# A change to a kernel

A Trainium2 kernel in raw Bass. Each change is traced through the code before it is run; then its result is given, and at the end why.

## The inputs

From the reference program:

~~~python
D_MODEL = 1024
BATCH = 1
SEQ = 256
DEPTH = 1
HEAD_DIM = 64
A_HEADS = 8
DIL_PATTERNS = ((128, 1), (512, 4), (2048, 16))
DIL_BLOCK = 128
B_HEADS = 8
B_KV_HEADS = 2
B_GROUP = B_HEADS // B_KV_HEADS
CMP_LEN = 32
CMP_STRIDE = 16
CMP_HIDDEN = 128
SEL_BLOCK = 64
SEL_TOPN = 16
SEL_Q_CHUNK = 64
CMP_OVERLAP = (1.0, 2.0, 2.0, 2.0, 1.0)
WIN_LEN = 512
WIN_BLOCK = 128
N_BRANCH = 3
REL_BUCKETS = 32
REL_MAX_DIST = 2048
N_HEADS_TOTAL = A_HEADS + B_HEADS
FFN_HIDDEN = ((-(-8 * D_MODEL // 3)) + 255) // 256 * 256
RMS_EPS = 1e-6
A_WIDTH = A_HEADS * HEAD_DIM
B_WIDTH = B_HEADS * HEAD_DIM
KV_WIDTH = B_KV_HEADS * HEAD_DIM
GATE_WIDTH = B_HEADS * N_BRANCH
IN_SPLITS = (A_WIDTH, A_WIDTH, A_WIDTH, B_WIDTH, KV_WIDTH, KV_WIDTH, KV_WIDTH, KV_WIDTH, KV_WIDTH, KV_WIDTH, GATE_WIDTH)
IN_WIDTH = sum(IN_SPLITS)
SCALE = HEAD_DIM ** -0.5
DEPTH_2 = 2
GRID_W = 64
CTX_LEN = 256
ATT_HEADS = 8
ATT_HEAD_DIM = 64
ATT_QK_DIM = ATT_HEADS * 2 * ATT_HEAD_DIM
Q_BLOCK = 128
def setup_inputs(seed=0):
    out = dict(first_inputs(seed))
    for name, value in second_inputs(seed + 1).items():
        if name != "x":
            out[name + "_2"] = value
    return out
def setup_inputs(seed=0):
    import zlib
    import numpy as np
    out = dict(_drawn_inputs(seed))
    spreads = {}
    factors = {'norm1_g': 6.628,
     'rel_bias': 3.438,
     'cmp_k_b1': 8.0,
     'cmp_v_b1': 8.0,
     'norm2_g': 3.781,
     'norm_f_g': 2.703,
     'norm_mix_g_2': 3.022,
     'conv_b_2': 8.0,
     'ssd_d_2': 8.0,
     'ssd_norm_g_2': 5.019,
     'lambda_q1_2': 3.237,
     'lambda_k1_2': 8.0,
     'lambda_q2_2': 6.235,
     'lambda_k2_2': 7.09,
     'attn_subln_g_2': 6.591}
    for name, (base, spread) in spreads.items():
        noise = np.random.default_rng([zlib.crc32(name.encode()), seed]).standard_normal(out[name].shape)
        drawn = base * np.exp(spread * noise) if base else spread * noise
        out[name] = jnp.asarray(drawn.astype(out[name].dtype))
    for name, factor in factors.items():
        out[name] = (out[name] * factor).astype(out[name].dtype)
    return out
~~~

## The kernel

This version passes the check below. Parts that the changes do not touch are left out, as marked.

~~~python
import math
from contextlib import ExitStack
import numpy as np
import concourse.bass as bass
from concourse import mybir
S = 256
T = 512
D = 1024
P = 128
KC = D // P
HD = 64
NEG = -1.0e30
# ... lines 13 to 41 left out
for _l in range(2):
    GEMMS |= {f"wout2{_l}": 8, f"f1{_l}": 32, f"f2{_l}": 8}
BARRIERS = {"wout1": 3}
SEGMENTS = {"wout1": 1, "down1": 2, "wout20": 2, "f20": 2, "wout21": 1, "f21": 0}
ALONE = {"down1": 2, "wout20": 2, "f20": 2, "wout21": 2, "f21": 2}
NORMS = {"wout1": 0, "down1": 1, "wout20": 2, "f20": 3, "wout21": 4, "f21": 5}
MID = {("ffn1", 8): (0, 2), ("down1", 2): (0, 4), ("wout20", 0): (0, 8), ("f10", 2): (1, 0), ("f10", 5): (1, 2),
       ("f10", 6): (1, 4), ("wout21", 0): (1, 8)}
def parts_of(pair):
    return [(pair[0], pair[1] + k, j) for k in range(2) for j in range(4)]
BESIDE = {}
for _ph, _steps, _parts in (("ffn1", range(1, 17, 2), parts_of((0, 2))), ("ffn1", (17, 19, 21), parts_of((0, 4))[:3]),
                            ("down1", range(5), parts_of((0, 4))[3:]), ("merge0", range(8), parts_of((0, 8))),
                            ("f10", range(24), parts_of((1, 0)) + parts_of((1, 2)) + parts_of((1, 4))),
                            ("merge1", range(8), parts_of((1, 8)))):
    for _s, _part in zip(_steps, _parts):
        BESIDE[_ph, _s] = _part
SUMMED = sorted(MID.values())
def conditions(pair):
    return 1 if pair[0] == 1 and pair[1] >= 4 else 2
GAP = {"wout1": (0, 0), "down1": (0, 6), "wout20": (0, 10), "f20": (1, 6), "wout21": (1, 10)}
QUICK = []
QUICK += [("fu", 0, 0)] + [(x, n, 0) for n in range(1, FC1 // 2) for x in ("fg", "fu")]
DOWN = len(QUICK)
QUICK += [("down1", n, b) for n in range(4) for b in range(3)]
MERGE, WOUT, F1, F2, END = [], [], [], [], []
for _l in range(2):
    MERGE.append(len(QUICK))
    QUICK += [(f"{x}{_l}", p, b) for p in range(4) for x in ("ga", "gs", "so", "ao") if p or x in ("so", "ao")
              for b in range(1 + (x == "so"))]
    WOUT.append(len(QUICK))
    QUICK += [(f"wout2{_l}", n, 0) for n in range(1, 4)]
    F1.append(len(QUICK))
    QUICK += [(f"f1{_l}", n, 0) for n in range(1, 16)]
    F2.append(len(QUICK))
    QUICK += [(f"f2{_l}", n, b) for n in range(4) for b in range(4)]
    END.append(len(QUICK) - 1)
UNGATED = -1
LAST_BLOCK = {"so0": 1, "so1": 1, "down1": 2, "f20": 3, "f21": 3}
def layer_of(j):
    return int(j >= MERGE[1])
def quick_keys(j):
    ph, n, b = QUICK[j]
    if ph in ("f20", "f21"):
        pair = [(ph, n, 4 * k + b) for k in range(2)]
    elif ph == "down1":
        pair = [(ph, n, 3 * k + b) for k in range(2)]
    elif ph in ("fg", "fu"):
        pair = [("ffn1", n, 2 * k + (ph == "fu")) for k in range(2)]
    elif ph[:2] in ("f1", "wo"):
        pair = [(ph, n // 2, 2 * (n % 2) + k) for k in range(2)]
    else:
        pair = [("merge", layer_of(j), 2 * n + k, ph[:2] + str(b) * (ph[:2] == "so")) for k in range(2)]
    return pair + [(ph + "sums", n, b, k) for k in range(2)]
def quick_first(j):
    return QUICK[j][2] == 0
def quick_last(j):
    return QUICK[j][2] == LAST_BLOCK.get(QUICK[j][0], 0)
def quick_group(j):
    return sum(quick_first(i) for i in range(j + 1)) - 1
GROUPS = quick_group(len(QUICK) - 1) + 1
def quick_banks(g):
    ph, n, _ = next(QUICK[j] for j in range(len(QUICK)) if quick_group(j) == g)
    if ph == "f21":
        return [4, 5, 5, 7]
    if ph[:2] == "wo":
        start = 4 * (n - 1)
    elif ph[:2] in ("fg", "fu"):
        start = 4 * (2 * n + (ph == "fu") - 1) + 2
    elif ph[:2] == "f1":
        start = 4 * (n - 1) + 2
    elif ph in ("down1", "f20"):
        start = 4 * n + 2
    else:
        start = 4 * (g - quick_group(MERGE[int(ph[2])])) + 2
    return [2 + (start + k) % 6 for k in range(4)]
def quick_half(j):
    return S if MERGE[0] <= j < MERGE[1] else P
def quick_depth(j):
    return 3 if QUICK[j][0] == "down1" and QUICK[j][2] == 2 else 4
# ... lines 122 to 128 stand in the diff
    bank = quick_banks(g)[k]
    for earlier in range(g - 1, -1, -1):
        if bank in quick_banks(earlier):
            return 3 * earlier + max(n for b, n in zip(quick_banks(earlier), (1, 1, 2, 3)) if b == bank)
    return 0
def tokens_of(j):
    ph, n, b = QUICK[j]
    of = {"ga0": "xn0", "gs0": "xn0", "ga1": "xn1", "gs1": "xn1", "fu": "fg"}.get(ph, ph)
    return of, n if ph in ("ga0", "gs0", "so0", "ao0") else 0, b
TOKEN_SUMS = []
for _j in range(len(QUICK)):
    if tokens_of(_j) not in [_job[:3] for _job in TOKEN_SUMS]:
        TOKEN_SUMS.append((*tokens_of(_j), _j))
def sums_job(j):
    return [job[:3] for job in TOKEN_SUMS].index(tokens_of(j))
def sums_again(k):
    of, n, b, _ = TOKEN_SUMS[k]
    return any(job[0] == of and job[2] == b for job in TOKEN_SUMS[:k])
def sums_before(k):
    return sum(3 if sums_again(i) else 4 for i in range(k))
FWD = [2, 3, 0, 1]
BWD = [3, 2, 1, 0]
FRONT = ("x0", "x1", "B", "C", "z0", "z1")
def early_z(l, g):
    return l == 0 and g > 0
def front_order(l, g):
    return (0, 1, 4, 2, 3, 5) if early_z(l, g) else range(6)
YORDER = ([2, 3, 0, 1], [0, 1])
JOBS = ["A0", "B0", "A1", "B1", "A2", "B2", "B3", "A3"]
STEPS = [("A0",), ("C",)]
for _j in JOBS[1:]:
    STEPS += [(_j,)] if _j[0] == "A" else [(_j, 1), (_j, 0)]
FIRST = ("A0q", "A0k", "A0v", "pos")
FILL = {0: (("c0", "c1"), ("B01", "par0", "B23", "mlp", "Bk", "hid", "Bv", "cmp")),
        1: (("A1q",), ()), 2: ((), ("A1k",)), 3: (("A1v",), ("h0",)), 4: (("A2q",), ()), 5: (("A2k",), ()), 6: (("A2v",), ("h1",)),
        7: (("h2", "h3"), ("par1",)), 8: (("A3q",), ("h4",)), 9: (("A3k",), ("h5",)), 10: (("A3v",), ("h6",)),
        11: (("h7", "par2"), ("par3", "par4", "par5"))}
EARLY = {12: (8, 4), 13: (4, 6), 14: (4, 0)}
PIECES = list(FIRST) + [x for k in sorted(FILL) for part in FILL[k] for x in part]
LAST_OF = {"A0k": "A0q", "A1k": "A1q", "A2k": "A2q", "A3k": "A3q"}
WIDE = {"A0v": ((0, 1024, P), (P, 2816, 24)), "C": ((0, 2048, S),), "BQ0": ((0, 1536, S),), "BQ1": ((0, 1792, S),),
        "BS": ((0, 2304, S),), "BV": ((0, 2560, S),)}
MIXER = ["A0q", "A0k"] + list(WIDE) + [f"A{_i}{_t}" for _i in (1, 2, 3) for _t in "qkv"]
def state_parts(l):
    parts = []
    for i, ch in enumerate(YORDER[l]):
        for d, order in enumerate((FWD, BWD)):
            if order.index(ch):
                parts.append((i, d, order.index(ch)))
    return parts
def t5_buckets(dist):
    large = 16 + (np.log(np.maximum(dist, 1).astype(np.float32) / np.float32(16))
                  / math.log(2048 / 16) * 16).astype(np.int32)
    return np.where(dist < 16, dist, np.minimum(large, 31))
def constants():
    c = np.zeros((P, C_END), np.float32)
    p = np.arange(P)
    c[:, C_ID:C_ID + P] = np.eye(P)
    c[:, C_UP:C_UP + P] = p[:, None] <= p[None]
    c[:, C_LO:C_LO + P] = p[:, None] >= p[None]
    c[:, C_ONE:C_ONE + P] = 1.0
    inv = np.float32(10000.0) ** (-np.arange(16, dtype=np.float32) / 16)
    t = np.arange(S)
    ang = np.concatenate([(t // 64).astype(np.float32)[:, None] * inv, (t % 64).astype(np.float32)[:, None] * inv], 1)
    c[:, C_COS:C_COS + S] = np.cos(ang).T[p % 32]
    c[:, C_SIN:C_SIN + S] = np.sin(ang).T[p % 32] * np.where(p % 64 < 32, 1.0, -1.0)[:, None]
    for qt in range(2):
        ends = np.arange(15) * 16 + 31
        c[:, C_CMP + 15 * qt:C_CMP + 15 * qt + 15] = np.where(ends[None] <= (p + 128 * qt)[:, None], 0.0, NEG)
    for m in range(4):
        c[m::32, C_SEL + m] = 1.0
    c[:, C_STK:C_STK + 32] = p[:, None] % 32 == np.arange(32)[None]
    dist = np.arange(LINE) - 127
    hot = (t5_buckets(np.maximum(dist, 0))[None] == np.arange(32)[:, None]).astype(np.float32)
    times = (dist <= 128).astype(int) + (dist % 4 == 0) + (dist % 16 == 0)
    dilated = np.where((dist >= 0) & (times > 0), np.log(np.maximum(times, 1)), NEG)
    causal = np.where(dist >= 0, 0.0, NEG)
    lines = np.concatenate([np.tile(dilated, (8, 1)), np.tile(causal, (8, 1))]).astype(np.float32)
    return {"const": c, "onehot": hot, "lines": lines}
def span(at, n):
# ... lines 209 to 211 left out
def weight_tiles(a):
# ... lines 213 to 262 left out
    for l in range(2):
# ... lines 264 to 279 left out
        for j in range(MERGE[l], F1[l]):
# ... lines 281 to 295 left out
        for i in range(8):
            for t in range(4):
                col((f"f1{l}", i, t), m1, (4 * i + t) * P)
                beside(f"f1{l}", 4 * i + t)
                if t % 2 and i + t > 1:
                    tiles += [(key, []) for key in quick_keys(F1[l] + 2 * i + t // 2 - 1)[2:]]
# ... lines 302 to 310 left out
def build(nc, a, out):
# ... lines 312 to 324 left out
    with ctx:
# ... lines 326 to 451 left out
        q_s, q_v, q_t, q_p1, q_p2, q_p7, q_rel = (
            sem(f"quick_{x}") for x in ("weights_summed", "weights_summed_by_vector", "tokens_summed", "first_kept", "second", "seventh", "read"))
# ... lines 454 to 496 left out
        def quarters(k):
# ... lines 498 to 505 left out
            else:
                n = k - sums_job(MERGE[0])
# ... lines 508 to 567 left out
        def _(pool):
# ... lines 569 to 630 left out
            for j in range(MERGE[0]):
                weights(j)
            pool.drain()
            for l in range(2):
# ... lines 635 to 684 left out
                for j in range(MERGE[l], END[l] + 1):
                    weights(j)
                    if j == MERGE[0] + 5:
# ... lines 688 to 697 left out
        def _(act):
# ... lines 699 to 885 left out
            for l in range(2):
# ... lines 887 to 1066 left out
                for j in range(MERGE[l], WOUT[l]):
# ... lines 1068 to 1083 left out
                for n in range(1, 16):
                    j = F1[l] + n - 1
# ... lines 1086 to 1104 left out
        def _(pe):
# ... lines 1106 to 1436 left out
            def quick(j):
# ... lines 1438 to 1455 left out
                if g == quick_group(MERGE[l]):
                    pe.wait_ge(m_sig, 16 * l + 2)
                if g == quick_group(MERGE[l]) + 1:
# ... lines 1459 to 1463 left out
                if j == F1[l] + 1:
# ... lines 1465 to 1477 left out
                if j == F1[l]:
# ... lines 1479 to 1483 left out
                if g == quick_group(MERGE[l]):
# ... lines 1485 to 1490 left out
                if j in (F1[l] - 1, END[l], MERGE[0] - 1):
# ... lines 1492 to 1501 left out
            for j in range(MERGE[0]):
# ... lines 1503 to 1509 left out
            for l in range(2):
# ... lines 1511 to 1797 left out
                for j in range(MERGE[l], WOUT[l]):
# ... lines 1799 to 1811 left out
                for j in range(WOUT[l], F1[l]):
# ... lines 1813 to 1825 left out
                for j in range(F1[l], END[l] + 1):
# ... lines 1827 to 1838 left out
        def _(dve):
# ... lines 1840 to 2161 left out
            def weights_summed(j):
                if not by_vector(j):
                    return
                wa, wb, w1, w2 = quick_weights(dve, j)
                K = quick_depth(j)
                V.tensor_tensor(w1[:, 0:K, :], wb[:, 0:K, :], wb[:, K:2 * K, :], ALU.add)
                dve.drain()
                V.tensor_tensor(wb[:, 0:K, :], wa[:, 0:K, :], wb[:, 0:K, :], ALU.subtract)
                V.tensor_tensor(w1[:, 4:4 + K, :], w1[:, 0:K, :], wa[:, 0:K, :], ALU.subtract)
                dve.drain()
                V.tensor_tensor(w2[:, 0:K, :], wa[:, K:2 * K, :], w1[:, 4:4 + K, :], ALU.subtract).then_inc(q_v, 1)
            residual("wout1", 2, 4, S, None)
            normed("wout1", S, lambda c, m: prm("norm2_g", k=c))
            weights_summed(0)
# ... lines 2176 to 2183 left out
            for j in range(DOWN):
                ph, i, _ = QUICK[j]
                weights_summed(j + 1)
# ... lines 2187 to 2200 left out
            for j in range(DOWN, MERGE[0]):
                ph, n, b = QUICK[j]
                if j + 1 < MERGE[0]:
                    weights_summed(j + 1)
# ... lines 2205 to 2214 left out
            for l in range(2):
# ... lines 2216 to 2346 left out
                    dve.drain()
                    carried(g, 1)
                    if more:
                        masked(g, 1)
                        conv(g + 1, 1)
                    dve.drain()
                    carried(g, 2)
                    if l == 0:
                        masked(g, 2)
                        masked(g, 3)
                    elif not more:
                        masked(g, 1)
                    if more:
                        conv(g + 1, 2)
                        conv(g + 1, 3)
                    if not more:
                        rope(0)
                    R("skip", 2 * g + 2)
                    R("gated", 2 * g + 2)
                    for t in range(2):
                        R("ychunk", n_ch * (g + 1))
                        y = yz[:, 2 * g + t, 0:nt]
                        V.tensor_tensor(y, y, PS[2 + t][:, 0:nt], ALU.add)
                    dve.drain()
                    for t in range(2):
                        y = yz[:, 2 * g + t, 0:nt]
                        V.tensor_tensor(y, y, zs[:, g % 2, t, 0:nt], ALU.mult).then_inc(ssd["y1"], 1)
                dve.wait_ge(cs_out, 16 * (l + 1))
                name = f"att{l}"
                nq = nt // P
                us = units[name]
                job0 = sums_job(MERGE[l])
                first_token_sums = tokens_summed(job0)
                def out_of(s):
                    h, qt = us[s][0:2]
                    dve.wait_ge(u_pv["att"], 32 * l + s + 1)
                    V.tensor_scalar(otm[:, qt, h, :], PS[7][:, qt * P:(qt + 1) * P], cola[:, s % 4, 4:5], None, ALU.mult)\
                        .then_inc(u_out["att"], 1)
                for s, (h, qt, k0, nk) in enumerate(us):
                    c = cola[:, s % 4, :]
                    dve.wait_ge(u_sc["att"], 32 * l + s + 1)
                    V.tensor_reduce(c[:, 0:2], PSA[:, 2 * (s % 2):2 * (s % 2) + 2, 0:nk], AX.X, ALU.max, negate=True)\
                        .then_inc(u_mx["att"], 1)
                    if h < 7 and qt == nq - 1 and l == 0:
                        rope(h + 1)
                    dve.wait_ge(u_ex["att"], 64 * l + 2 * s + 2)
                    V.reciprocal(c[:, 4:6], c[:, 2:4])
                    dve.drain()
                    V.scalar_tensor_tensor(out=c[:, 6:7], in0=c[:, 2:3], scalar=c[:, 5:6], in1=small[:, 20 + l:21 + l],
                                           op0=ALU.mult, op1=ALU.mult)
                    dve.drain()
                    V.scalar_tensor_tensor(out=Pa[:, s % 2, 0, 0:nk], in0=Pa[:, s % 2, 1, 0:nk], scalar=c[:, 6:7],
                                           in1=Pa[:, s % 2, 0, 0:nk], op0=ALU.mult, op1=ALU.add).then_inc(u_pn["att"], 1)
                    if s == 0:
                        dve.wait_ge(ssd_sum, l + 1)
                        V.tensor_scalar(ssq[:, 0:nt], PS[6][:, 0:nt], 1.0 / DI, EPS, ALU.mult, ALU.add).then_inc(ssd_ms, 1)
                    if h < 7 and qt == nq - 1 and l == 1:
                        rope(h + 1)
                    if s:
                        out_of(s - 1)
                    if (10 if l else 20) <= s < (14 if l else 24):
                        next(first_token_sums, None)
                out_of(len(us) - 1)
                dve.wait_ge(o_sq, 32 * l + len(us))
                V.tensor_scalar(oss[:, 0:nq, :], oss[:, 0:nq, :], 1.0 / P, EPS, ALU.mult, ALU.add).then_inc(o_ms, 1)
                dve.wait_ge(o_rt, l + 1)
                V.reciprocal(oss[:, 0:nq, :], oss[:, 0:nq, :])
                dve.drain()
                for qt in range(nq):
                    V.tensor_tensor(otm[:, qt, :, :], otm[:, qt, :, :], oss[:, qt, :].unsqueeze(2).to_broadcast([P, 8, P]),
                                    ALU.mult).then_inc(o_nm, 1)
                for qt in range(nq):
                    for half in range(2):
                        dve.wait_ge(o_tr, 8 * l + 2 * qt + half + 1)
                        V.tensor_scalar(attT[:, 4 * half:4 * half + 4, qt * P:(qt + 1) * P],
                                        PS[2 * (qt % 2) + half][:, :].rearrange("p (h q) -> p h q", h=4),
                                        small[:, 24 + l:25 + l], None, ALU.mult).then_inc(o_kept, 1)
                dve.wait_ge(ssd_rt, l + 1)
                V.reciprocal(ssq[:, 0:nt], ssq[:, 0:nt])
                dve.drain()
                for k in (1, 2):
# ... lines 2428 to 2434 stand in the diff
                        sums(f"merge{l}", 2 * p)
                    if ph[:2] == "ao":
                        sums(f"merge{l}", 2 * p + 1)
                    k = sums_job(j) + 1
# ... lines 2439 to 2444 stand in the diff
                        gate = kept7[1][:, 0:2 * nt]
                        dve.wait_ge(m_sig, 16 * l + 4 * p + 4)
                        V.tensor_tensor(gate.rearrange("p (a n) -> p a n", a=2), gate.rearrange("p (a n) -> p a n", a=2),
                                        ssq[:, 0:nt].unsqueeze(1).to_broadcast([P, 2, nt]), ALU.mult)
                        dve.drain()
                        V.tensor_tensor(pair, pair, gate, ALU.mult)
                    if ph[:2] == "ao":
                        dve.drain()
                        V.tensor_tensor(kept_at(j), kept_at(j), kept7[0][:, 0:2 * nt], ALU.mult)
                        dve.drain()
                        V.tensor_tensor(pair, pair, kept_at(j), ALU.add).then_inc(m_free, 2)
                k = sums_job(WOUT[l])
                dve.drain()
                last_sums_of_wout = tokens_summed(k)
                for _ in range(3):
                    next(last_sums_of_wout)
                wout = f"wout2{l}"
                if l == 0:
                    dve.wait_ge(h_ready, 1)
                for t in range(2):
                    made(dve, (wout, 0, t))
                    if t:
                        for _ in last_sums_of_wout:
                            pass
                    for m, lo, hi in segments(nt):
                        last = gained(t, m, PS[6 + t][:, lo:hi], 16, S, l)
                    last.then_inc(g_free, 1)
                for j in range(WOUT[l], F1[l]):
                    n = QUICK[j][1]
                    if j + 1 < F1[l]:
                        weights_summed(j + 1)
                    summed(wout, 2 * n - 2, nt)
                    summed(wout, 2 * n - 1, nt)
                    if n == 2:
                        adds(*MID[wout, 0])
                    combined(j, 16)
                normed(wout, nt, lambda c, m: acol[:, 1, c, m:m + 1])
                f1, f2, first1, first2, final = f"f1{l}", f"f2{l}", F1[l], F2[l], END[l]
                dve.wait_ge(n_sh, 8 * NORMS[f"wout2{l}"])
                k = sums_job(first1)
                sums_of_tokens = tokens_summed(k)
                for _ in range(3):
                    next(sums_of_tokens)
                sums(f1, 0)
                made(dve, (f1, 0, 1))
                for _ in sums_of_tokens:
                    pass
                adds(*GAP[f"wout2{l}"])
                sums(f1, 1)
                weights_summed(first1)
                k = sums_job(first2)
                for j in range(first1, final + 1):
                    ph, n, b = QUICK[j]
                    if j < final:
                        weights_summed(j + 1)
                    if ph == f1:
                        sums(f1, 2 * n)
                        sums(f1, 2 * n + 1)
                        if n % 2 == 0:
                            between(f1, n // 2 - 1)
                    if ph == f1 and n in (13, 15):
                        dve.wait_ge(g_free, 4 + g_before[f1] + 4 * (n - 11))
                        all_summed(k + (n - 13) // 2)
                    if ph == f2 and n == 0 and b < 2:
                        used(first2 - 1)
                        dve.wait_ge(g_free, 4 + g_before[f1] + 8 * (b + 3))
                        all_summed(k + 2 + b)
                    if ph == f2 and n and b == 0:
                        summed(f2, 2 * n - 2, nt)
                        summed(f2, 2 * n - 1, nt)
                    if quick_last(j):
                        combined(j, 40 if ph == f2 else None)
                        if ph == "f21":
                            dve.drain()
                            for c in (2 * n, 2 * n + 1):
                                V.tensor_scalar(xnT[:, c, S:T], hT[:, c, 0:S], prm("final", k=c), None, ALU.mult)\
                                    .then_inc(n_hg, 1)
                if l == 0:
                    normed(f2, T, lambda c, m: acol[:, 0, c, m:m + 1])
            dve.wait_ge(n_rt, roots("f21"))
# ... lines 2525 to 2549 left out
~~~

## The check

Each version is built for the chip and then run in the instruction-level simulator with its race detector on. The run must end, and the outputs must be finite and agree with the reference within bounds. A version can fail by a data race, a semaphore race, a deadlock, NaN or inf, wrong values, a read of memory that it has not written, or a refusal by the build. The simulator fills memory that was never written with NaN and refuses most reads of bytes that still belong to an earlier tile. The race detector takes semaphore waits and drains, with what follows from them, as order. Queue order serves between TensorE's matmuls and transposes, except in the row-tile case below; on another engine it does not order a compute instruction's write after an earlier compute instruction's read, whatever the distance. It also counts as data races, when nothing orders them, two engines on one PSUM bank and 32-partition quadrant, reads included; two matmuls from different row tiles of one tiling mode into one bank and quadrant; and two Pool instructions in which different Q7 cores both read or both write the same 16 partitions, the cores being counted from each operand's start partition. A wait on an engine's compute instruction covers its earlier compute instructions. Most reads of SBUF or PSUM bytes last written under another tensor's name are refused, padding included.

## Change 1, to the kernel above

~~~diff
--- before.py
+++ after.py
@@ -122,7 +122,7 @@
 def third_at(j):
     return 2 * P if QUICK[j][0] == "f21" else 0
 def by_vector(j):
-    return False
+    return (j < MERGE[0] or MERGE[1] <= j < F1[1]) and j % 2 == 1
 def weights_made(j):
     return sum(by_vector(i) == by_vector(j) for i in range(j + 1))
 def quick_released(g, k):
@@ -2428,7 +2428,6 @@
                     all_summed(job0 + k)
                 sums(f"merge{l}", 0)
                 for j in range(MERGE[l], WOUT[l]):
-                    weights_summed(j + 1)
                     ph, p, b = QUICK[j]
                     pair = flat((mT, mT1)[l][:, 2 * p:2 * p + 2, :])
                     if ph[:2] == "so" and b == 0 and p:
@@ -2439,6 +2438,7 @@
                     if k >= job0 + 3 and TOKEN_SUMS[k][3] == j + 1 < WOUT[l]:
                         used(TOKEN_SUMS[k - 1][3] - 1)
                         all_summed(k)
+                    weights_summed(j + 1)
                     if quick_last(j):
                         combined(j)
                     if ph[:2] == "so" and b == 1:
~~~

### Trace

1. The hunks, in order.
   - Hunk 1: `by_vector(j)` goes from `False` to true for odd j with `j < MERGE[0] or MERGE[1] <= j < F1[1]`. It touches the Pool/Vector split of weight sums, the semaphores `q_s` and `q_v`, and `weights_made(j)`.
   - Hunk 2: removes `weights_summed(j + 1)` from the head of the merge loop on the Vector engine.
   - Hunk 3: puts the same call after the optional `all_summed(k)` and before `combined(j)`.

2. Index values. The printed `QUICK +=` lines use FC1 = FFN_HIDDEN/128. FFN_HIDDEN: ceil(8192/3) = 2731, rounded up to 256 gives 2816, so FC1 = 22 and FC1 // 2 = 11. The first group has 1 + 20 = 21 entries, DOWN = 21. down1 adds 12, MERGE[0] = 33. Merge: p = 0 gives so, so, ao (3); p = 1..3 give ga, gs, so, so, ao (5 each), total 18. WOUT[0] = 51, F1[0] = 54, F2[0] = 69, END[0] = 84, MERGE[1] = 85, WOUT[1] = 103, F1[1] = 106. Odd j in 1..31 and 85..105 move to Vector.

3. Is every Vector-owned j called exactly once, in order? `weights_summed(0)` returns at once. The DOWN loop covers j + 1 = 1..21; the next loop covers 22..32 under `if j + 1 < MERGE[0]`. Layer 1 merge covers 86..103, the WOUT loop 104..105, `weights_summed(first1)` covers 106 (even, not owned), and the f1/f2 loop returns for all.
   Who calls 85 = MERGE[1]? It is odd and inside the range, so Vector owns it. In layer 0 the loop `for j in range(first1, final + 1)` calls `weights_summed(j + 1)` only `if j < final`; final = 84, so its last call is 84. The layer 1 merge loop starts at j = 85 and calls 86. The printed Vector lines of the merge tail contain no call for 85.

4. Could a left-out line make that call? Lines 2216 to 2346 stand between `for l in range(2):` and the printed rest of the ssd code; the lines before `for j in range(MERGE[l], WOUT[l])` are `all_summed(job0 + k)`, `sums(f"merge{l}", 0)`. Lines 2176 to 2183, 2187 to 2200 and 2205 to 2214 precede the layer loop. A call `weights_summed(MERGE[l])` may stand in 2216 to 2346, which is unseen. For MERGE[0] = 33 the second loop's guard `if j + 1 < MERGE[0]` skips 33 deliberately, so a separate call for MERGE[l] at the top of a layer is plausible by structure: either it stands there or the block starts with Pool owning it.

5. The Pool side: `for j in range(MERGE[l], END[l] + 1): weights(j)` covers 85, and `weights` (unseen) presumably skips `by_vector(j)`. `weights_made(j)` counts per owner, so the tensor engine would wait on `q_v` for 85 at count 16 + 1 = 17. Without a Vector call for 85 the next Vector sum, 87, is called at j = 86, after Vector does the work of j = 85, `combined(85)` only if last: QUICK[85] is `("so1", 0, 0)`, LAST_BLOCK 1, so not last. QUICK[86] is `("so1", 0, 1)`, last.
   At j = 86 the call for 87 would then raise `q_v` to 17, and the tensor engine would take 85 with unsummed weights. That would be wrong data or a race, if the call is missing.

6. Does the move in hunk 3 close a cycle? At loop j the call for j + 1 follows `used(TOKEN_SUMS[k - 1][3] - 1)` and `all_summed(k)`. `used` waits for a product at or before j, whose weights Vector made in an earlier trip. `combined(j)` needs product j, whose weights were made in trip j − 1. No product j + 1 is awaited before the call. This closes for layer 1, and layer 0 merge calls return.

7. Operands inside `weights_summed`. First sum writes `w1[:, 0:K]`; a drain follows. Then `wb[:, 0:K]` is overwritten in place, and `w1[:, 4:4+K]` reads `w1[:, 0:K]` and `wa`. Drain. Then w2 reads `wa[:, K:2K]` and `w1[:, 4:4+K]`, with `then_inc(q_v, 1)`. For K = 3, down1 block 2, slots 4..6 are used. The increment's wait covers earlier Vector instructions. All operands are SBUF tensors on 128 partitions; legal.
   Reuse: waits for the weights' arrival and for the slots' release are in `quick_weights`, left out; it takes `dve` as the engine, so it is written for either caller.

8. Pairing of the first range: odd j = 1..31 is 16 sums, call order ascending, matching `weights_made` 1..16. Early trips: j = 0 calls 1 before `combined`, no inversion. The f2 and f1 ranges remain on Pool.

9. Weighing: the Vector calls cover 1..32, 86..103, 104..105, and no printed call covers 85, though the changed predicate gives 85 to Vector. The parity and the bound `MERGE[1] <= j` make this decisive unless a left-out line at the head of the layer supplies it. The head of the loop is unseen, and the two guards (`j + 1 < MERGE[0]`, `j < final`) both stop short of MERGE[l] as if a call stood elsewhere. The riskiest new access is Vector's sum of 85; the move in hunk 3 looks like a considered companion that avoids a wait cycle. The forecast leans to a pass, with a race or hang at 85 as the main alternative.

Verdict before the run: it passes the check (chance of passing: 60 in 100).

### Result

The version deadlocked.

~~~text
DeadlockException: Deadlock detected!
simulate(): machine quiescent with 8 timeline(s) still parked — deadlock:
  Core 0: DVE waits for PE, PE waits for DVE.
  Core 0: DVE is stuck at I-20709 (TensorTensor, kernel.py:2167): slot_used1 (Sem113) is 51 and must be >= 52. PE I-14389 (Matmult, kernel.py:1449) would add 1, but comes 4 instructions after I-14385, where PE is stuck; 18 more instructions would add to it.
  Core 0: PE is stuck at I-14385 (EventSemaphore, just before kernel.py:1449): quick_weights_summed_by_vector (Sem238) is 16 and must be >= 17. DVE I-20714 (TensorTensor, kernel.py:2172) would add 1, but comes 5 instructions after I-20709, where DVE is stuck; 9 more instructions would add to it.
  Core 0: SP is stuck at I-1129 (EventSemaphore, just before kernel.py:559): slot_used1 (Sem113) is 51 and must be >= 52. PE I-14389 (Matmult, kernel.py:1449) would add 1, but comes 4 instructions after I-14385, where PE is stuck; 18 more instructions would add to it.
  Core 0: PL is stuck at I-2761 (EventSemaphore, just before kernel.py:625): slot_full3 (Sem103) is 464 and must be >= 480. SP I-1132 (DMACopy, kernel.py:559) would add 16, but comes 2 instructions after I-1129, where SP is stuck; 5 more instructions would add to it.
  Core 0: ACT is stuck at I-5930 (Activation, kernel.py:701): quick_second (Sem241) is 86 and must be >= 87. PE I-14419 (Matmult, kernel.py:1449) would add 1, but comes 30 instructions after I-14385, where PE is stuck; 50 m
~~~

## Trying a fix

Step 5 found it. PE needs `quick_weights_summed_by_vector` 17, the sum of 85, while DVE at 2167 is likely already in 87, wanting `slot_used1` 52 from PE's product 85. Layer 1 needs its own `weights_summed(MERGE[l])`; DVE evidently reaches the loop without product 85.

~~~diff
--- before.py
+++ after.py
@@ -2428,4 +2428,5 @@
                     all_summed(job0 + k)
                 sums(f"merge{l}", 0)
+                weights_summed(MERGE[l])
                 for j in range(MERGE[l], WOUT[l]):
                     ph, p, b = QUICK[j]
~~~

Vector now makes 85 before 87, so count 17 belongs to 85 and PE can go on to release the slot. In layer 0 the call returns, since 33 is not Vector's. The failed run passed everything before this place without 85. The main risk is a second cycle that the first hid, most likely at trip 102, where the sum of 103 stands before `combined(102)` and may need a slot held by the first output tiles. A pass is likelier than not. Chance of passing: 72 in 100.

The patched version passed the check.

The pass confirms that the missing sum of 85 was the fault, and that the cycle feared at trip 102 does not arise; the patched version was not run on a chip. The patch cures it and keeps the whole change. Its tie to slots "held by the first output tiles" was a guess at left-out lines. The placement of hunks 2 and 3 was not tested alone. No other Vector-owned block lacks a call.

## Why change 1 failed

A loop that sums `j + 1` never makes its own first block, so where that block is Vector's something ahead of the loop must make it: the last trip of the loop before, as `j = 102` does for 103, or a priming call. Nothing made 85. With `return False` no call was needed; in layer 0, `by_vector(33)` is still false. The count bears this out: one increment and "9 more" make 10, the odd j of 87 to 105. On a chip the same waits could not be met; the Trainium skill's page Debugging Trainium Hangs names unsatisfiable semaphore waits as a cause.

The trace in hindsight. Steps 3 to 5 found the fault, which step 9 puts as "no printed call covers 85". Step 4 then supposed a call in the unseen lines, and step 9 took the two guards as a sign that one existed. The printed pattern points the other way: the priming calls `weights_summed(0)` and `weights_summed(first1)` stand visibly beside the loops they serve, while the merge loop has only `all_summed(job0 + k)` and `sums(f"merge{l}", 0)` just ahead of it. With `by_vector` returning `False`, nothing had tested for such a call.

Step 5's "would then raise `q_v` to 17" is false in this run: the sum of 87 never finishes, because it waits for a slot that PE has not released. Step 6 asked only about `used` and `combined`. It passed over the wait inside the sum itself, and said that the weights of the products awaited came from Vector in an earlier trip, though the even ones are Pool's and no trip made those of 85. Its "This closes for layer 1" is therefore false of the failing version; with 85 summed first, the patched version ran to the end with the move of hunk 3 in place.

To carry over. When a predicate hands work to another engine whose loop runs one item ahead with `j + 1`, list every item the predicate selects and name the call that makes it, above all the first item of each loop. A missing call that the printed lines show should weigh more than a call supposed to stand elsewhere.
